# A change to a kernel

A Trainium2 kernel in raw Bass. Each change is traced through the code before it is run; then its result is given, and at the end why.

## The inputs

From the reference program:

~~~python
D_MODEL = 1024
BATCH = 1
SEQ = 256
DEPTH = 2
N_MIXERS = 2
N_POOL_LAYERS = (DEPTH + 1) // 2
N_ATTN_LAYERS = DEPTH // 2
ALPHA = (2.0 * DEPTH) ** 0.25
BETA = (8.0 * DEPTH) ** -0.25
LN_EPS = 1e-5
POOL_WINDOWS = (2, 4, 8, 16)
N_GROUPS = len(POOL_WINDOWS)
GROUP_W = D_MODEL // N_GROUPS
HEAD_DIM = 64
N_HEADS = D_MODEL // (2 * HEAD_DIM)
V_DIM = 2 * HEAD_DIM
D_ATTN = N_HEADS * V_DIM
Q_BLOCK = 128
NUM_BUCKETS = 32
MAX_EXACT = NUM_BUCKETS // 2
MAX_DISTANCE = 128
D_FF = ((int(math.ceil(8 * D_MODEL / 3)) + 255) // 256) * 256
DEPTH_2 = 1
N_HEADS_A = 8
N_HEADS_B = 8
D_A = N_HEADS_A * HEAD_DIM
D_B = N_HEADS_B * HEAD_DIM
N_IDX_HEADS = 8
IDX_DIM = 64
D_RNN = 512
N_RNN_BLOCKS = 8
RNN_BLOCK = D_RNN // N_RNN_BLOCKS
CONV_WIDTH = 4
LRU_C = 8.0
D_FF_2 = 4 * D_MODEL
MOBA_BLOCK = 256
MOBA_TOPK = 3
DSA_MAX_TOPK = 256
N_BUCKETS = 32
N_BRANCHES = 3
N_ATTN_HEADS = N_HEADS_A + N_HEADS_B
EPS = 1e-6
NEG = -1e30
D_IN = sum(IN_SPLITS)
_drawn_inputs = setup_inputs
def setup_inputs(seed=0):
    out = dict(first_inputs(seed))
    for name, value in second_inputs(seed + 1).items():
        if name != "x":
            out[name + "_2"] = value
    return out
def setup_inputs(seed=0):
    import zlib
    import numpy as np
    out = dict(_drawn_inputs(seed))
    spreads = {}
    factors = {'pool_scale': 4.373, 'subln_g': 5.042, 'b_r_2': 8.0, 'b_i_2': 6.576}
    for name, (base, spread) in spreads.items():
        noise = np.random.default_rng([zlib.crc32(name.encode()), seed]).standard_normal(out[name].shape)
        drawn = base * np.exp(spread * noise) if base else spread * noise
        out[name] = __import__('jax').numpy.asarray(drawn.astype(out[name].dtype))
    for name, factor in factors.items():
        out[name] = (out[name] * factor).astype(out[name].dtype)
    return out
~~~

## The kernel

This version passes the check below. Parts that the changes do not touch are left out, as marked.

~~~python
import math
from contextlib import ExitStack
import numpy as np
import concourse.bass as bass
from concourse import mybir
F32 = mybir.dt.float32
F32R = mybir.dt.float32r
ALU = mybir.AluOpType
ACT = mybir.ActivationFunctionType
P = 128
SEQ = 256
NT = SEQ // P
D = 1024
KT = D // P
# ... lines 15 to 20 left out
WINDOWS = (2, 4, 8, 16)
NG = len(WINDOWS)
# ... lines 23 to 30 left out
CT = D_RNN // P
# ... lines 32 to 44 left out
UW = 2048
SLOTS = 3
CH = 256
NCH = DFF // CH
NCH2 = DFF2 // CH
U_FFN = [0, 0]
# ... lines 51 to 65 left out
U_MLP = U_WO2 + 4
U_END = U_MLP + 2 * NCH2
A_MOBA, A_DSA, A_END = 8, 12, 16
# ... lines 69 to 80 left out
    for unit in range(U_QI, U_GATE):
# ... lines 82 to 96 left out
CHUNKS = [(0, 0), (0, 1), (1, 0), (1, 1), (0, 2), (1, 2)]
ROWS = {}
# ... lines 99 to 103 left out
NROWS = _row
# ... lines 105 to 128 left out
def build(nc, t, out):
    with ExitStack() as ctx:
        def sb(name, shape, dt=F32):
            return ctx.enter_context(nc.sbuf_tensor(name, shape, dt))
        def sem(name):
            return ctx.enter_context(nc.semaphore(name))
        raw = [sb(f"raw{s}", [P, UW]) for s in range(SLOTS)]
        w_hi = [sb(f"w_hi{s}", [P, UW], F32R) for s in range(SLOTS)]
        w_lo = [sb(f"w_lo{s}", [P, UW], F32R) for s in range(SLOTS)]
        x = sb("x_rows", [P, NT, D])
        x_both = sb("x_both", [P, KT, 2 * SEQ], F32R)
        x_hi, x_lo = x_both[:, :, 0:SEQ], x_both[:, :, SEQ:2 * SEQ]
        table = sb("table", [P, 16, SEQ])
        gb = sb("gb", [P, 3, D])
        ident = sb("ident", [P, P])
# ... lines 144 to 157 left out
        rstd = sb("rstd", [P, 16])
        minus_half = sb("minus_half", [P, 1])
        nmax = sb("nmax", [P, 2, 2])
# ... lines 161 to 164 left out
        arena = sb("arena", [P, 13728])
        arena_r = sb("arena_r", [P, 6144 + 32], F32R)[:, 32:]
        def view(at, *dims):
            n = int(np.prod(dims))
            v = arena[:, at:at + n]
            if len(dims) == 2:
                v = v.rearrange("p (a b) -> p a b", a=dims[0])
            if len(dims) == 3:
                v = v.rearrange("p (a b c) -> p a b c", a=dims[0], b=dims[1])
            return v
        ffn_e, ffn_t, ffn_h = view(0, 512), view(512, 512), view(1024, 512)
        gate_sum, up_sum = (view(1536 + 512 * i, 2, 256) for i in range(2))
        h_hi, h_lo = ([arena_r[:, at + 1024 * j:at + 1024 * j + 512].rearrange("p (a b) -> p a b", a=2)
# ... lines 178 to 184 stand in the diff
        v1, o1 = view(0, NT, D), view(2048, NT, D)
        qk = [view(4096 + 512 * i, 2, SEQ) for i in range(2)]
        logit, prob_e, prob, prob_t = view(5120, 2, 384), view(5888, 2, 384), view(6656, 2, 384), view(7424, 2, 384)
        v_a, v_b = view(0, NT, 512), view(1024, NT, 512)
        qi, ki, dots = view(2048, 4, SEQ), view(3072, SEQ), view(3328, 2, 384)
        score, work, chosen = view(8192, 384), view(8576, 384), view(8960, 384)
        y_hi = arena_r[:, 0:3072].rearrange("p (b k n) -> p b k n", b=3, k=4)
        y_lo = arena_r[:, 3072:6144].rearrange("p (b k n) -> p b k n", b=3, k=4)
# ... lines 193 to 199 stand in the diff
        vec_dram = nc.dram_tensor("bias_vectors", (24, 384), F32, kind="Internal").ap()
        raw_in = [sem(f"raw_in{s}") for s in range(SLOTS)]
        hi_done = sem("hi_done")
        lo_done = sem("lo_done")
        unit_done = sem("unit_done")
# ... lines 205 to 211 left out
        up2_read = sem("up2_read")
# ... lines 213 to 216 left out
        x_in = [sem(f"x_in{i}") for i in range(NT)]
        small_in = sem("small_in")
# ... lines 219 to 225 left out
        set_done = sem("set_done")
        wri_zero = sem("wri_zero")
        pe_start = sem("pe_start")
# ... lines 229 to 231 left out
        pool_copied = sem("pool_copied")
# ... lines 233 to 236 left out
        s_link = sem("s_link")
        var_ready = sem("var_ready")
# ... lines 239 to 244 stand in the diff
        xf1_ready = sem("xf1_ready")
        x_rounded = sem("x_rounded")
        x_ready = sem("x_ready")
# ... lines 248 to 253 stand in the diff
        lam_prod = sem("lam_prod")
        small_read = sem("small_read")
# ... lines 256 to 291 left out
        def half(h):
            return slice(h * 512, (h + 1) * 512)
# ... lines 294 to 296 left out
        SMALL = 16 * (len(ROWS) + 4)
# ... lines 298 to 304 left out
        def load(eng, unit, slot, parts, waits=True):
            if waits:
                eng.wait_ge(lo_done, unit - (SLOTS - 1))
            for dst, src in parts:
                eng.dma_start(dst, src).then_inc(raw_in[slot], 16)
# ... lines 310 to 319 left out
        def load_ffn(eng, f, between=None):
            u0 = U_FFN[f]
            gate, up, down = t["w_gate"][f], t["w_up"][f], t["w_down"][f]
# ... lines 323 to 341 left out
        def load_mlp(eng):
            up, down = t["w_up_2"], t["w_down_2"]
# ... lines 344 to 354 left out
            load_unit(eng, U_END - 1, by_rows(down, DFF2 // P - 2, 2, 0, D))
        @block.sync
        def _(eng):
# ... lines 358 to 365 stand in the diff
            def load_ln0():
                for r, name in enumerate(("ln_mix_g", "ln_mix_b")):
                    src = t[name].rearrange("a b -> (a b)")[0:D]
                    eng.dma_start(gb[:, r, :], src.partition_broadcast(P)).then_inc(ln0_in, 16)
# ... lines 370 to 403 left out
            for i in range(NT):
                for h in range(2):
                    eng.wait_ge(out_ready, 2 * i + h + 1)
                    eng.dma_start(out[i * P:(i + 1) * P, half(h)], x[:, i, half(h)]).then_inc(stored, 16)
            eng.wait_ge(stored, 2 * 16 * NT)
            eng.wait_ge(vec_out, 16)
        def mm(*a, **k):
            return nc.tensor.matmul(*a, skip_group_check=True, **k)
# ... lines 412 to 415 left out
        def project(slot, outs, hi, lo, nk=KT):
# ... lines 417 to 428 left out
        def project_apart(slot, banks, narrow_first=False, between=None):
            turns = [(part(w_hi, slot, KT), 2 * SEQ), (part(w_lo, slot, KT), SEQ)]
            if narrow_first:
                turns.reverse()
            for n, (w, cols) in enumerate(turns):
                if n and between:
                    between()
                last = apart(banks, w, cols, range(KT), n == 0)
# ... lines 437 to 443 stand in the diff
            eng.wait_ge(lo_done, unit + 1)
            return apart(banks, wlo, SEQ, range(KT), False)
        def first_project(eng, unit, rounds):
# ... lines 447 to 453 stand in the diff
                        last = three(o, whi[:, k, c], wlo[:, k, c], x_hi[:, k, :], x_lo[:, k, :],
                                     (j, k) == (0, 0), k == KT - 1)
            return last
        def row_phase(eng, unit, rounds, begin):
            for j in range(begin, 2):
                eng.wait_ge(lo_done, unit + j + 1)
                if j == 0:
                    eng.wait_ge(x_ready, 4 * rounds + 2)
                rows((unit + j) % SLOTS, acc, x_hi, x_lo, 2 * j, 2, D, False, False).then_inc(unit_done, 1)
            eng.wait_ge(lo_done, unit + 3)
            eng.wait_ge(x_ready, 4 * rounds + 4)
            last_pair(eng, unit + 2, (x_hi, x_lo, 4), (x_hi, x_lo, 6))
        def rows(slot, banks, hi, lo, k0, nk, width, first, final, tiles=range(NT), between=None):
# ... lines 467 to 481 left out
        def last_pair(eng, unit, first, second, ready=None):
# ... lines 483 to 509 left out
        pair45, pair67 = [bank[4], bank[5]], [bank[6], bank[7]]
# ... lines 511 to 514 left out
        def pe_norm(eng, ev, src, quarters):
            for i, h in quarters:
                count, b = quarter(ev, i, h)
                eng.wait_ge(n_ready, count)
                for k in range(4):
                    last = nc.tensor.transpose(b[:, k * P:(k + 1) * P],
                                               src[:, i, (4 * h + k) * P:(4 * h + k + 1) * P], ident[:, :])
                last.then_inc(n_turned, 1)
        def keep_warm(b, n):
            for _ in range(n):
                mm(b[:, 0:P], ident[:, :], ident[:, :], start=True, stop=True)
        def pe_norm_end(eng, ev, src, idle, rounds):
            pe_norm(eng, ev, src, ((0, 0), (0, 1)))
# ... lines 528 to 534 stand in the diff
            def gate_up(i, unit, final=False):
                eng.wait_ge(lo_done, unit + 1)
                eng.wait_ge(gate_read, i + f * NCH)
                project_apart(slots[0], pair45).then_inc(unit_done, 1)
                eng.wait_ge(lo_done, unit + 2)
                eng.wait_ge(up_read, i + f * NCH)
                if final:
                    project(slots[1], two6, x_hi, x_lo).then_inc(unit_done, 1)
                else:
                    project_apart(slots[1], pair67, True).then_inc(unit_done, 1)
            def down(i, unit, slot):
                eng.wait_ge(lo_done, unit + 1)
# ... lines 547 to 553 stand in the diff
            eng.wait_ge(seeded, 8 + 4 * f)
            down(0, u0 + 4, slots[2])
            with eng.Fori(2, NCH - 1) as i:
                unit = i * 3 + (u0 - 1)
                gate_up(i, unit)
                down(i - 1, unit + 2, slots[2])
            end = u0 + 3 * NCH
            gate_up(NCH - 1, end - 4, True)
            eng.wait_ge(lo_done, end - 1)
            eng.wait_ge(h_ready, (f + 1) * NCH - 1)
# ... lines 564 to 571 stand in the diff
                else:
                    project_apart(slot, pair45).then_inc(unit_done, 1)
            def down(i, unit, slot):
                eng.wait_ge(lo_done, unit + 1)
                eng.wait_ge(m_ready, i + 1)
                rows(slot, acc, h_hi[0], h_lo[0], 0, 2, D, False, False).then_inc(unit_done, 1)
# ... lines 578 to 584 stand in the diff
                    unit = i * 6 + (U_MLP + 1 + 2 * j)
                    up(i * 3 + (j + 1), unit, (U_MLP + 1 + 2 * j) % SLOTS)
                    down(i * 3 + j, unit + 1, (U_MLP + 2 + 2 * j) % SLOTS)
            for c in range(NCH2 - 3, NCH2):
                unit = U_MLP + 2 * c - 1
                up(c, unit, unit % SLOTS, c == NCH2 - 1)
# ... lines 591 to 593 left out
            eng.wait_ge(m_ready, NCH2 - 1)
            last_pair(eng, U_END - 2, (h_hi[0], h_lo[0], 0), (h_hi[1], h_lo[1], 0),
                      lambda: eng.wait_ge(m_ready, NCH2))
# ... lines 597 to 721 left out
                project(unit % SLOTS, [bank[6 + j // 2][:, (j % 2) * 256:(j % 2) * 256 + 256] for j in range(4)],
                        y_hi[:, b], y_lo[:, b], nk=4).then_inc(unit_done, 1)
# ... lines 724 to 733 stand in the diff
                for k in range(KT):
                    b, o, g = bank[4 + k // 2], (k % 2) * 256, k // 2
                    last = mm(b[:, o + dst:o + dst + src.stop - src.start], x[:, i, k * P:(k + 1) * P],
                              pool_m[:, g, src], start=(i == 0 and k % 2 == 0), stop=(i == 1))
# ... lines 738 to 745 stand in the diff
                        eng.wait_ge(pool_copied, g + 1)
                        if g % 2 == 0:
# ... lines 748 to 750 left out
                    for k in range(2):
                        last = mm(acc[i][g // 2][:, (g % 2) * 256:(g % 2) * 256 + 256],
                                  pool_d[:, 2 * g + k, i * P:(i + 1) * P], pool_w[:, g, k, :],
# ... lines 754 to 770 stand in the diff
                 lambda: pe_norm(eng, V_NORM, x, ((1, 0), (1, 1))))
            eng.wait_ge(x_ready, 4 * V_NORM + 2)
            rows(U_V % SLOTS, acc, x_hi, x_lo, 0, 2, D, True, False, (1,)).then_inc(unit_done, 1)
            for j in range(1, 4):
                eng.wait_ge(lo_done, U_V + j + 1)
                if j == 2:
                    eng.wait_ge(x_ready, 4 * V_NORM + 4)
                rows((U_V + j) % SLOTS, acc, x_hi, x_lo, 2 * j, 2, D, False, j == 3).then_inc(unit_done, 1)
# ... lines 779 to 797 left out
            eng.wait_ge(x_ready, 4 * O_NORM + 2)
# ... lines 799 to 801 left out
            rows(U_WO % SLOTS, acc, x_hi, x_lo, 0, 2, D, True, False, (1,)).then_inc(unit_done, 1)
# ... lines 803 to 805 left out
            rows((U_WO + 1) % SLOTS, acc, x_hi, x_lo, 2, 2, D, False, False).then_inc(unit_done, 1)
            eng.wait_ge(o_copied, HEADS)
            pe_norm(eng, O_NORM, o1, ((0, 1), (1, 1)))
            eng.wait_ge(proj_copied, HEADS)
            for i in range(NT):
# ... lines 811 to 825 stand in the diff
                r = raw[slot][:, 0:72 * KT].rearrange("p (k c) -> p k c", k=KT)
                return [[(o[:, :, 0:64], r[:, :, 0:64]), (o[:, :, 64:128], r[:, :, 0:64]),
                         (o[:, :, 128:136], r[:, :, 64:72])] for o in (part(w, slot, KT) for w in (w_hi, w_lo))]
            return [[(w[slot][:, :], raw[slot][:, :])] for w in (w_hi, w_lo)]
        def round_unit(eng, unit, slot, landed, fresh=False, indexer=False):
# ... lines 831 to 844 stand in the diff
                round_unit(eng, unit, unit % SLOTS, 32 * (unit // SLOTS + 1), unit < SLOTS, unit == U_KI)
        def v_split(eng, unit):
            if unit < U_END:
                rest_unit(eng, unit, unit % SLOTS, unit == U_KI)
        def s_out_transposed(eng, h):
            count, b = quarter(O_NORM, 0, h)
            eng.wait_ge(n_turned, count)
            nc.scalar.activation(xf[:, 4 * h:4 * h + 4, 0:P], b[:, :].rearrange("p (k t) -> p k t", k=4),
                                 ACT.Identity, scale=sub_gain[:, 0:1]).then_inc(xf0_ready, 1)
        def s_high(eng, ev, i, h):
            eng.wait_ge((xf0_ready, xf1_ready)[i], h + 1)
            q = slice(i * P, (i + 1) * P)
            nc.scalar.activation(x_hi[:, 4 * h:4 * h + 4, q], xf[:, 4 * h:4 * h + 4, q],
                                 ACT.Copy).then_inc(x_rounded, 1)
        def s_round(eng, ev, i, h):
            count, b = quarter(ev, i, h)
            eng.wait_ge(n_turned, count)
            nc.scalar.activation(x_hi[:, 4 * h:4 * h + 4, i * P:(i + 1) * P],
                                 b[:, :].rearrange("p (k t) -> p k t", k=4), ACT.Copy).then_inc(x_rounded, 1)
        def s_rounds(eng, ev, tiles=range(NT)):
            for i in tiles:
                for h in range(2):
                    s_round(eng, ev, i, h)
        def s_seed(eng, n, factor):
            for i in range(NT):
                for h in range(2):
                    eng.wait_ge(n_ready, n + 2 * i + h + 1)
                    nc.scalar.activation(acc[i][h], x[:, i, half(h)], ACT.Copy, scale=factor).then_inc(seeded, 1)
        hidden_rows = ffn_h.rearrange("p (a b) -> p a b", a=2)
        def s_ffn(eng, f):
            u0 = U_FFN[f]
            def tanh_of(i):
                eng.wait_ge(gate_read, i + (f * NCH + 1))
                nc.scalar.activation(ffn_e.rearrange("p (a b) -> p a b", a=2), gate_sum, ACT.Tanh,
                                     scale=0.5).then_inc(tanh_done, 1)
            def round_h(i, before, buf=0):
# ... lines 881 to 883 left out
                nc.scalar.activation(h_hi[buf], hidden_rows, ACT.Copy).then_inc(h_rounded, 1)
# ... lines 885 to 903 left out
        def s_mlp(eng):
            def round_h(i, before, buf=0):
# ... lines 906 to 908 left out
                nc.scalar.activation(h_hi[buf], hidden_rows, ACT.Copy).then_inc(m_rounded, 1)
# ... lines 910 to 951 left out
        def s_copy_unit(eng, unit):
            eng.wait_ge(unit_done, unit + 1)
            both = bank[5 if unit in BANK5 else 4][:, :].rearrange("p (a b) -> p a b", a=2)
            if unit == U_KI:
                nc.scalar.activation(wi_t[:, :], bank[4][0:IDX_HEADS, SEQ:2 * SEQ], ACT.Copy)
                nc.scalar.activation(ki, bank[4][:, 0:SEQ], ACT.Copy).then_inc(proj_copied, 1)
# ... lines 958 to 966 left out
            nc.scalar.activation(dst, both, ACT.Copy).then_inc(proj_copied, 1)
# ... lines 968 to 1001 left out
        def s_merged(eng, h):
            eng.wait_ge(merged_ready, h + 1)
            nc.scalar.activation(x_hi[:, 4 * h:4 * h + 4, :], merged[:, 4 * h:4 * h + 4, :],
                                 ACT.Identity, scale=0.5).then_inc(merged_rounded, 1)
        def s_gates(eng):
            for c in range(6):
                for j in range(3):
                    s_split(eng, U_GATE + 3 * c + j + 2)
                    if (c, j) == (0, 0):
# ... lines 1011 to 1018 left out
                        for i in range(NT):
                            for h in range(2):
                                nc.scalar.activation(acc[i][h], x[:, i, half(h)], ACT.Copy).then_inc(seeded, 1)
                        eng.wait_ge(proj_copied, len(COPIED))
                        nc.scalar.activation(gl, yc, ACT.Square).then_inc(gelu_sq, 1)
                    if (c, j) == (1, 2):
                        eng.wait_ge(ri_sig, CT)
                        for n in range(CT):
                            nc.scalar.activation(rt[:, n, :], gr[:, n, :], ACT.Tanh, scale=lru_c[:, n:n + 1])
                            nc.scalar.activation(ra[:, n, :], gr[:, n, :], ACT.Exp, scale=lru_c[:, n:n + 1])
                            last = nc.scalar.activation(rq[:, n, :], gr[:, n, :], ACT.Exp,
                                                        scale=lru_c[:, CT + n:CT + n + 1])
                        last.then_inc(lru_act, 1)
                        eng.wait_ge(gelu_z, 1)
                        nc.scalar.activation(gl, gl, ACT.Tanh, scale=GELU_B).then_inc(gelu_t, 1)
                    if (c, j) == (2, 2):
                        eng.wait_ge(lru_u2, 1)
                        nc.scalar.activation(rt, rt, ACT.Sqrt, scale=-0.25).then_inc(lru_root, 1)
                    if (c, j) == (4, 0):
                        eng.wait_ge(yc_ready, 1)
                        nc.scalar.activation(y_hi[:, 2], yc, ACT.Copy).then_inc(yc_rounded, 1)
# ... lines 1040 to 1042 left out
                    if j < 2:
# ... lines 1044 to 1046 left out
                        nc.scalar.activation(sig[:, 2 * j:2 * j + 2, :],
                                             bank[4 + j][:, :].rearrange("p (a b) -> p a b", a=2),
                                             ACT.Tanh, scale=0.5).then_inc(gate_act, 1)
            s_merged(eng, 1)
        def s_rms(eng, n, tiles=range(NT)):
            for i in tiles:
                for h in range(2):
                    if n == 0:
                        eng.wait_ge(z_ready, 2 * i + h + 1)
                        src = x[:, i, half(h)]
                    else:
                        quarter_done(eng, 2 + n, U_MLP if n == 1 else U_END, i, h)
                        src = acc[i][h]
                    nc.scalar.activation(sq_scr[:, i, half(h)], src, ACT.Square,
# ... lines 1061 to 1066 stand in the diff
            for name, (row, n) in ROWS.items():
                eng.dma_start(prow[row:row + n, :], t[name]).then_inc(small_in, 16)
# ... lines 1069 to 1074 stand in the diff
                for h in range(2):
                    nc.scalar.activation(acc[i][h], x[:, i, half(h)], ACT.Copy, scale=ALPHA).then_inc(seeded, 1)
            for g in range(NG):
# ... lines 1078 to 1089 stand in the diff
            eng.wait_ge(unit_done, U_V - 2)
            s_round(eng, V_NORM, 0, 0)
            s_split(eng, U_V + 1)
            s_round(eng, V_NORM, 0, 1)
            s_rounds(eng, V_NORM, (1,))
            eng.wait_ge(v_start, 1)
            nc.scalar.activation(sp[:, 2, :], sp[:, 1, :], ACT.Exp, scale=-1.0).then_inc(s_link, 1)
# ... lines 1097 to 1121 left out
            s_split(eng, U_WO + 3)
            s_out_transposed(eng, 1)
            for i in range(NT):
                s_high(eng, O_NORM, i, 1)
            s_split(eng, U_WO + 4)
            s_split(eng, U_FFN[1] + 1)
# ... lines 1128 to 1137 stand in the diff
                s_split(eng, U_WO2 + j + 2)
            s_rms(eng, 1, (0,))
            s_split(eng, U_MLP + 1)
            s_rms(eng, 1, (1,))
            eng.wait_ge(unit_done, U_MLP)
            s_rounds(eng, 5)
# ... lines 1144 to 1152 left out
        V = nc.vector
# ... lines 1154 to 1157 left out
        def variance(out_cols, src, factor, eps):
            V.tensor_scalar(vareps[:, out_cols], src, factor, eps, ALU.mult, ALU.add).then_inc(var_ready, 1)
            var_count[0] += 1
            return var_count[0]
        def v_low(eng, ev, i, h):
            count, b = quarter(ev, i, h)
            eng.wait_ge(x_rounded, count)
            k, q = slice(4 * h, 4 * h + 4), slice(i * P, (i + 1) * P)
            src = xf[:, k, q] if ev == O_NORM else b[:, :].rearrange("p (k t) -> p k t", k=4)
            V.tensor_tensor(x_lo[:, k, q], src, x_hi[:, k, q].bitcast(F32), ALU.subtract).then_inc(x_ready, 1)
        def v_out_tile1(eng, h):
            count, b = quarter(O_NORM, 1, h)
            eng.wait_ge(n_turned, count)
            V.tensor_tensor(xf[:, 4 * h:4 * h + 4, P:SEQ], b[:, :].rearrange("p (k t) -> p k t", k=4),
                            sub_gain[:, 0:1].unsqueeze(2).broadcast_to([P, 4, P]), ALU.mult).then_inc(xf1_ready, 1)
# ... lines 1173 to 1179 left out
        def v_rows(eng, link, i, n, ready):
# ... lines 1181 to 1184 left out
            eng.wait_ge(rstd_ready, n)
            for h in range(2):
                V.scalar_tensor_tensor(x[:, i, half(h)], x[:, i, half(h)], rstd[:, i:i + 1], gb[:, 1, half(h)],
                                       ALU.mult, ALU.add).then_inc(ready, 1)
# ... lines 1189 to 1204 left out
        def v_merged_low(eng, h):
            eng.wait_ge(merged_rounded, h + 1)
            k = slice(4 * h, 4 * h + 4)
            V.scalar_tensor_tensor(x_lo[:, k, :], merged[:, k, :], 0.5, x_hi[:, k, :].bitcast(F32),
                                   ALU.mult, ALU.subtract).then_inc(x_ready, 2)
        def rms_variance(eng, link, n_rms, i):
            eng.wait_ge(ss_ready, 4 * n_rms + 2 * i + 2)
            link(V.tensor_tensor(sumsq[:, i, 2:3], sumsq[:, i, 0:1], sumsq[:, i, 1:2], ALU.add))
            return variance(slice(i, i + 1), sumsq[:, i, 2:3], 1.0 / D, EPS)
        def v_rms_rows(eng, i, n, row, in_psum):
            eng.wait_ge(rstd_ready, n)
            for h in range(2):
                src = acc[i][h] if in_psum else x[:, i, half(h)]
                V.scalar_tensor_tensor(nbuf[:, i, half(h)], src, rstd[:, i:i + 1], gb[:, row, half(h)],
                                       ALU.mult, ALU.mult).then_inc(n_ready, 1)
        def both_halves(o, b):
            return V.tensor_reduce(o, banks8[:, b:b + 2, :].rearrange("p a (h t) -> p a t h", h=2),
                                   mybir.AxisListType.X, ALU.add)
        def v_ffn(eng, f):
            u0 = U_FFN[f]
            def gate_total(i, gate_unit):
                eng.wait_ge(unit_done, gate_unit + 1)
                both_halves(gate_sum, 4).then_inc(gate_read, 1)
            def silu(i):
                eng.wait_ge(tanh_done, i + (f * NCH + 1))
                V.scalar_tensor_tensor(ffn_t, ffn_e, 1.0, gate_sum.rearrange("p a b -> p (a b)"), ALU.add,
                                       ALU.mult).then_inc(silu_done, 1)
            def hidden(i, up_unit, direct=None):
                eng.wait_ge(unit_done, up_unit + 1)
                total = direct
                if direct is None:
                    both_halves(up_sum, 6).then_inc(up_read, 1)
# ... lines 1237 to 1244 left out
            def low(i, buf=0):
                eng.wait_ge(h_rounded, i + (f * NCH + 1))
                V.tensor_tensor(h_lo[buf], ffn_h.rearrange("p (a b) -> p a b", a=2), h_hi[buf].bitcast(F32),
                                ALU.subtract).then_inc(h_ready, 1)
# ... lines 1249 to 1264 left out
            unit = u0 + 3 * NCH - 4
            v_split(eng, unit + 2)
            gate_total(NCH - 1, unit)
            v_split(eng, unit + 3)
            silu(NCH - 1)
            hidden(NCH - 1, unit + 1, bank[6][:, :])
# ... lines 1271 to 1283 stand in the diff
                    eng.wait_ge(m_ready, i)
                V.scalar_tensor_tensor(ffn_h, total, 0.0, other, ALU.max, ALU.mult).then_inc(sq_done, 1)
            def low(i, buf=0):
                eng.wait_ge(m_rounded, i + 1)
                V.tensor_tensor(h_lo[buf], ffn_h.rearrange("p (a b) -> p a b", a=2), h_hi[buf].bitcast(F32),
                                ALU.subtract).then_inc(m_ready, 1)
# ... lines 1290 to 1296 stand in the diff
                    rest_unit(eng, unit + 2, nxt % SLOTS)
                    square(i * 3 + (j + 1), unit)
                    rest_unit(eng, unit + 3, (nxt + 1) % SLOTS)
                    low(i * 3 + (j + 1))
            for c in range(NCH2 - 3, NCH2):
                v_split(eng, U_MLP + 2 * c + 1)
# ... lines 1303 to 1305 left out
        def v_logits(eng, link, a):
# ... lines 1307 to 1313 left out
            for m in range(2):
                slot = a if a < A_MOBA else 8 + 2 * (a - A_MOBA) + m if a < A_DSA else 2 * (a - A_DSA) + m
# ... lines 1316 to 1337 left out
        def v_out_step(eng, a):
# ... lines 1339 to 1342 left out
            else:
                b, pr = (a - A_MOBA) // 4, (a - A_MOBA) % 4
                eng.wait_ge(o_squared, a + 1)
                V.tensor_tensor(y_lo[:, b, pr, :], bank[5][:, 0:SEQ], y_hi[:, b, pr, :].bitcast(F32),
                                ALU.subtract).then_inc(o_copied, 1)
# ... lines 1348 to 1364 left out
        def v_topk_round(eng, link):
# ... lines 1366 to 1368 left out
            for i, c in enumerate(TILE_COLS):
                last = V.match_replace(work[:, c], top8[:, i, :], work[:, c], TAKEN)
# ... lines 1371 to 1377 stand in the diff
                ins = V.scalar_tensor_tensor(o, xc[:, n, tap:tap + 256], col("conv_w_2", 4 * tap + n), o,
                                             ALU.mult, ALU.add)
# ... lines 1380 to 1401 left out
        def v_gates(eng, link):
            for c in range(6):
                half, b = CHUNKS[c]
                for j in range(3):
# ... lines 1406 to 1411 left out
                    if (c, j) == (1, 1):
                        eng.wait_ge(gelu_sq, 1)
                        link(V.tensor_scalar(gl, gl, GELU_A, 1.0, ALU.mult, ALU.add))
                        V.tensor_tensor(gl, gl, yc, ALU.mult).then_inc(gelu_z, 1)
# ... lines 1416 to 1431 left out
                    if (c, j) == (3, 1):
                        V.scalar_tensor_tensor(yc, yc, 0.5, gr, ALU.mult, ALU.mult).then_inc(yc_ready, 1)
                    if (c, j) == (4, 0):
                        eng.wait_ge(yc_rounded, 1)
                        V.tensor_tensor(y_lo[:, 2], yc, y_hi[:, 2].bitcast(F32), ALU.subtract).then_inc(y_ready, 1)
# ... lines 1437 to 1453 left out
                            else:
                                ins.then_inc(merged_ready, 1)
# ... lines 1456 to 1462 stand in the diff
                scale = gb[:, 2, half(h)].rearrange("p (g d) -> p g d", g=2).unsqueeze(2).broadcast_to([P, 2, 2, 256])
                V.tensor_tensor(w, w, scale, ALU.mult).then_inc(pool_scaled, 1)
# ... lines 1465 to 1473 left out
            V.tensor_scalar(sub_gain[:, :], col("subln_g"), 1.0 - LAMBDA_INIT, None, ALU.mult).then_inc(v_start, 1)
# ... lines 1475 to 1491 left out
            def v_out_variance(h):
                eng.wait_ge(o_squared, 4 * h + 4)
                g = slice(4 * h, 4 * h + 4)
                V.tensor_scalar(by_head[0][:, :, g], sumsq[:, :, g], 1.0 / VD, LN_EPS,
                                ALU.mult, ALU.add).then_inc(var_ready, 1)
                var_count[0] += 1
                return var_count[0]
            def v_out_rows(h, n):
                eng.wait_ge(rstd_ready, n)
                eng.wait_ge(o_copied, 4 * h + 4)
                for i in range(NT):
                    o = o1[:, i, half(h)].rearrange("p (h v) -> p h v", h=4)
                    r = by_head[1][:, i, 4 * h:4 * h + 4].unsqueeze(2).broadcast_to([P, 4, VD])
                    V.tensor_tensor(o, o, r, ALU.mult).then_inc(n_ready, 1)
# ... lines 1506 to 1531 left out
            v_low(eng, O_NORM, 0, 1)
            v_out_tile1(eng, 1)
            v_low(eng, O_NORM, 1, 1)
            v_split(eng, U_WO + 3)
            v_split(eng, U_WO + 4)
            v_layernorm(eng, link, 3, lambda i, h: quarter_done(eng, 1, U_FFN[1], i, h), gb_in, 16 * 5,
# ... lines 1538 to 1555 stand in the diff
            v_gates(eng, link)
            v_merged_low(eng, 1)
            for j in range(3):
                v_split(eng, U_WO2 + j + 2)
            eng.wait_ge(gb_in, 16 * 9)
            v_rms_rows(eng, 0, rms_variance(eng, link, 1, 0), 1, True)
            n_rms = rms_variance(eng, link, 1, 1)
# ... lines 1563 to 1569 left out
            for i in range(NT):
                eng.wait_ge(rstd_ready, rms_variance(eng, link, 2, i))
                for h in range(2):
                    V.scalar_tensor_tensor(x[:, i, half(h)], acc[i][h], rstd[:, i:i + 1], gb[:, 0, half(h)],
                                           ALU.mult, ALU.mult).then_inc(out_ready, 1)
        @block.gpsimd
        def _(eng):
            G = nc.gpsimd
            def load_gb(*names_layers):
                for name, k, r in names_layers:
                    src = t[name].rearrange("a b -> (a b)")[k * D:(k + 1) * D]
                    eng.dma_start(gb[:, r, :], src.partition_broadcast(P)).then_inc(gb_in, 16)
            done = [0, 0]
            def ln_root():
                at = slice(done[1], done[1] + 1)
                eng.wait_ge(var_ready, done[0] + 1)
                G.tensor_tensor(rstd[:, at], vareps[:, at], minus_half[:, :], ALU.pow).then_inc(rstd_ready, 1)
                done[0] += 1
            def ln_roots():
# ... lines 1589 to 1602 stand in the diff
            eng.wait_ge(pool_scaled, 2)
            load_gb(("ln_ffn_g", 0, 0), ("ln_ffn_b", 0, 1), ("norm_mix_g_2", 0, 2))
# ... lines 1605 to 1607 left out
            def toeplitz(slot, head, n=2):
# ... lines 1609 to 1613 left out
            eng.wait_ge(pe_start, 3)
            G.memset(wri, 0.0).then_inc(wri_zero, 1)
# ... lines 1616 to 1621 left out
            eng.wait_ge(n_ready, 8)
            load_gb(("ln_mix_g", 1, 0), ("ln_mix_b", 1, 1))
            for h in range(2):
# ... lines 1625 to 1627 left out
                G.tensor_tensor(r, v, minus_half[:, 0:1].unsqueeze(2).broadcast_to([P, NT, 4]), ALU.pow)\
                    .then_inc(rstd_ready, 1)
                done[0] += 1
            ln_roots()
            eng.wait_ge(n_ready, 16)
# ... lines 1633 to 1639 left out
            eng.wait_ge(n_ready, 20)
            load_gb(("final_norm_g_2", 0, 0), ("norm_mlp_g_2", 0, 1))
            eng.wait_ge(x_ready, 20)
            G.memset(xc[:, :, 0:3], 0.0).then_inc(set_done, 1)
# ... lines 1644 to 1670 left out
~~~

## The check

Each version is built for the chip and then run in the instruction-level simulator with its race detector on. The run must end, and the outputs must be finite and agree with the reference within bounds. A version can fail by a data race, a semaphore race, a deadlock, NaN or inf, wrong values, a read of memory that it has not written, or a refusal by the build. The simulator fills memory that was never written with NaN and refuses most reads of bytes that still belong to an earlier tile. The race detector takes semaphore waits and drains, with what follows from them, as order. Queue order serves between TensorE's matmuls and transposes, except in the row-tile case below; on another engine it does not order a compute instruction's write after an earlier compute instruction's read, whatever the distance. It also counts as data races, when nothing orders them, two engines on one PSUM bank and 32-partition quadrant, reads included; two matmuls from different row tiles of one tiling mode into one bank and quadrant; and two Pool instructions in which different Q7 cores both read or both write the same 16 partitions, the cores being counted from each operand's start partition. A wait on an engine's compute instruction covers its earlier compute instructions. Most reads of SBUF or PSUM bytes last written under another tensor's name are refused, padding included.

## Change 1, to the kernel above

~~~diff
--- before.py
+++ after.py
@@ -178,7 +178,8 @@
                        for j in range(2)] for at in (0, 512))
         pool_m, pool_w, pool_d = view(0, NG, 2 * P + REACH), view(2048, NG, 2, 256), view(4096, KT, SEQ)
         onehot, vec, tab = arena[0:33, 12288:12672], arena[0:24, 13056:13440], arena[0:33, 13440:13464]
-        warm = arena[:, 8192:8320]
+        warm, scale_row = arena[:, 8192:8320], arena[0:1, 6144:7168]
+        opener = arena_r[:, 0:512]
         lp, lprod, ones = arena[0:64, 13464:13468], arena[0:64, 13468:13470], arena[0:64, 13472:13600]
         prow = arena[0:NROWS, 13600:13728]
         xf, nbuf = view(8192, KT, SEQ), view(10240, NT, D)
@@ -193,7 +194,7 @@
         xc, conv, yc, wri = view(9344, CT, 260), view(10384, CT, SEQ), view(11408, CT, SEQ), view(12432, 2, CT, P)
         gr, gi, ra, rt = (view(4096 + 1024 * i, CT, SEQ) for i in range(4))
         rq, gl = view(12432, CT, SEQ), view(8192, CT, SEQ)
-        head_scr, sq_scr = view(10240, NT, P), nbuf
+        head_scr, sq_scr = view(10240, NT, P), view(8192, NT, D)
         merged, sig, prod = view(0, KT, SEQ), view(2048, 4, SEQ), view(3072, 4, SEQ)
         banks8 = ctx.enter_context(nc.psum_tensor("bank", [P, 8, 512], F32))
         bank = [banks8[:, i, :] for i in range(8)]
@@ -239,6 +240,7 @@
         rstd_ready = sem("rstd_ready")
         ss_ready = sem("ss_ready")
         z_ready = sem("z_ready")
+        zg_ready = sem("zg_ready")
         n_ready = sem("n_ready")
         n_turned = sem("n_turned")
         xf0_ready = sem("xf0_ready")
@@ -248,6 +250,8 @@
         psum_open = sem("psum_open")
         seeded = sem("seeded")
         scale_in = sem("scale_in")
+        scale_spread = sem("scale_spread")
+        scale_copied = sem("scale_copied")
         ln0_in = sem("ln0_in")
         lam_in = sem("lam_in")
         causal_in = sem("causal_in")
@@ -358,8 +362,6 @@
             eng.dma_start(pool_m, t["c_pool"]).then_inc(pool_m_in, 16)
             for i in range(NT):
                 eng.dma_start(x[:, i, :], t["x"][i * P:(i + 1) * P, :]).then_inc(x_in[i], 16)
-            eng.dma_start(gb[:, 2, :], t["pool_scale"].rearrange("a b -> (a b)").partition_broadcast(P))\
-                .then_inc(scale_in, 16)
             mix = t["pool_w"].rearrange("g (k p) d -> p g k d", p=P)
             for h in range(2):
                 eng.dma_start(pool_w[:, 2 * h:2 * h + 2], mix[:, 2 * h:2 * h + 2]).then_inc(pool_w_in[h], 16)
@@ -437,7 +439,7 @@
             return last
         def first_apart(eng, unit, rounds, banks):
             whi, wlo = (part(w, unit % SLOTS, KT) for w in (w_hi, w_lo))
-            eng.wait_ge(hi_done, unit + 1)
+            eng.wait_ge(hi_done, 2 * unit + 2)
             for h in range(2):
                 eng.wait_ge(x_ready, 4 * rounds + 2 * h + 2)
                 apart(banks, whi, 2 * SEQ, range(4 * h, 4 * h + 4), True)
@@ -447,7 +449,7 @@
             whi, wlo = (part(w, unit % SLOTS, KT) for w in (w_hi, w_lo))
             eng.wait_ge(lo_done, unit + 1)
             for h in range(2):
-                eng.wait_ge(x_ready, 4 * rounds + 2 * h + 2)
+                eng.wait_ge(x_ready, 4 * rounds + h + 3)
                 for j, o in enumerate(two4):
                     for k in range(4 * h, 4 * h + 4):
                         c = slice(j * P, (j + 1) * P)
@@ -528,7 +530,7 @@
             keep_warm(bank[5], idle)
             pe_norm(eng, ev, src, ((1, 0), (1, 1)))
             eng.wait_ge(x_ready, 4 * rounds + 1)
-            keep_warm(bank[4], 5)
+            keep_warm(bank[4], 3)
         def pe_ffn(eng, f, rounds):
             u0 = U_FFN[f]
             slots = [(u0 + 2 + j) % SLOTS for j in range(3)]
@@ -547,7 +549,7 @@
                 eng.wait_ge(h_ready, i + (f * NCH + 1))
                 rows(slot, acc, h_hi[0], h_lo[0], 0, 2, D, False, False).then_inc(unit_done, 1)
             first_apart(eng, u0, rounds, pair45).then_inc(unit_done, 1)
-            eng.wait_ge(hi_done, u0 + 2)
+            eng.wait_ge(hi_done, 2 * u0 + 4)
             project_apart((u0 + 1) % SLOTS, pair67, False,
                           lambda: eng.wait_ge(lo_done, u0 + 2)).then_inc(unit_done, 1)
             gate_up(1, u0 + 2)
@@ -564,8 +566,11 @@
             last_pair(eng, end - 2, (h_hi[0], h_lo[0], 0), (h_hi[1], h_lo[1], 0),
                       lambda: eng.wait_ge(h_ready, (f + 1) * NCH))
         def pe_mlp(eng):
-            def up(i, unit, slot, final=False):
+            def up(i, unit, slot, final=False, fresh=False):
                 eng.wait_ge(lo_done, unit + 1)
+                if fresh:
+                    project_apart(slot, pair67).then_inc(unit_done, 1)
+                    return
                 eng.wait_ge(up2_read, i)
                 if final:
                     project(slot, two4, x_hi, x_lo).then_inc(unit_done, 1)
@@ -578,7 +583,7 @@
             first_apart(eng, U_MLP, 6, pair45).then_inc(unit_done, 1)
             for j in range(3):
                 unit = U_MLP + 1 + 2 * j
-                up(j + 1, unit, unit % SLOTS)
+                up(j + 1, unit, unit % SLOTS, fresh=j == 0)
                 down(j, unit + 1, (unit + 1) % SLOTS)
             with eng.Fori(1, (NCH2 - 1) // 3 - 1) as i:
                 for j in range(3):
@@ -724,10 +729,19 @@
         @block.tensor
         def _(eng):
             eng.wait_ge(set_done, 1)
-            for n in range(4 * KT // 2):
-                c = n % 4 * P
-                last = mm(bank[n // 4][:, c:c + P], warm, warm, start=(c == 0), stop=True)
+            for n in range(4):
+                last = mm(bank[n][:, :], opener[:, 0:P], opener, start=True, stop=True)
             last.then_inc(psum_open, 1)
+            eng.wait_ge(set_done, 3)
+            for _ in range(4):
+                mm(bank[6][:, 0:P], warm, warm, start=True, stop=True)
+            eng.wait_ge(scale_in, 16)
+            for h in range(2):
+                mm(bank[4 + h][:, :], ones[0:1, :], scale_row[:, half(h)], start=True, stop=True)\
+                    .then_inc(scale_spread, 1)
+            for _ in range(3):
+                mm(bank[6][:, 0:P], warm, warm, start=True, stop=True)
+            eng.wait_ge(scale_copied, 2)
             eng.wait_ge(pool_m_in, 16)
             for i, (src, dst) in enumerate(((slice(0, P + REACH), 0), (slice(P + REACH, 2 * P + REACH), P))):
                 eng.wait_ge(x_in[i], 16)
@@ -738,8 +752,15 @@
                     if i and k % 2:
                         last.then_inc(pooled, 1)
             eng.wait_ge(pool_copied, 1)
-            for _ in range(10):
+            for _ in range(3):
                 mm(bank[4][:, 0:P], warm, warm, start=True, stop=True)
+            eng.wait_ge(pool_copied, NG)
+            eng.wait_ge(small_in, SMALL)
+            nc.tensor.transpose(bank[7][:, 0:NROWS], prow, ident[0:NROWS, 0:NROWS]).then_inc(pe_start, 1)
+            eng.wait_ge(set_done, 5)
+            mm(bank[7][0:24, 64:448], tab, onehot, start=True, stop=True).then_inc(pe_start, 1)
+            eng.wait_ge(lam_prod, 1)
+            mm(bank[7][:, 448:450], ones, lprod, start=True, stop=True).then_inc(pe_start, 1)
             for i in range(NT):
                 for g in range(NG):
                     if i == 0:
@@ -754,17 +775,11 @@
                                   start=False, stop=(k == 1))
                     if g % 2:
                         last.then_inc(mixed, 1)
-            eng.wait_ge(small_in, SMALL)
-            nc.tensor.transpose(bank[7][:, 0:NROWS], prow, ident[0:NROWS, 0:NROWS]).then_inc(pe_start, 1)
-            eng.wait_ge(set_done, 4)
-            mm(bank[7][0:24, 64:448], tab, onehot, start=True, stop=True).then_inc(pe_start, 1)
-            eng.wait_ge(lam_prod, 1)
-            mm(bank[7][:, 448:450], ones, lprod, start=True, stop=True).then_inc(pe_start, 1)
             eng.wait_ge(small_read, 4)
-            pe_norm_end(eng, 0, x, 16, 0)
+            pe_norm_end(eng, 0, x, 12, 0)
             pe_ffn(eng, 0, 0)
             pe_norm(eng, V_NORM, x, ((0, 0), (0, 1)))
-            keep_warm(bank[5], 6)
+            keep_warm(bank[5], 3)
             eng.wait_ge(lo_done, U_V + 1)
             eng.wait_ge(x_ready, 4 * V_NORM + 1)
             rows(U_V % SLOTS, acc, x_hi, x_lo, 0, 2, D, True, False, (0,),
@@ -811,15 +826,15 @@
                 for h in range(2):
                     mm(acc[i][h], alpha_ident[:, :], x[:, i, half(h)], start=False, stop=False)
             row_phase(eng, U_WO, 2, 2)
-            pe_norm_end(eng, 3, x, 24, 3)
+            pe_norm_end(eng, 3, x, 13, 3)
             pe_ffn(eng, 1, 3)
-            keep_warm(bank[5], 30)
-            pe_norm_end(eng, 4, nbuf, 14, 4)
+            keep_warm(bank[5], 12)
+            pe_norm_end(eng, 4, nbuf, 12, 4)
             pe_mixer(eng)
             pe_gates(eng)
             eng.wait_ge(seeded, 16)
             row_phase(eng, U_WO2, 5, 0)
-            pe_norm_end(eng, 5, nbuf, 16, 6)
+            pe_norm_end(eng, 5, nbuf, 7, 6)
             pe_mlp(eng)
         def split_views(slot, indexer):
             if indexer:
@@ -831,14 +846,25 @@
             eng.wait_ge(raw_in[slot], landed)
             if not fresh:
                 eng.wait_ge(unit_done, unit - (SLOTS - 1))
-            for o, i in split_views(slot, indexer)[0]:
-                last = nc.scalar.activation(o, i, ACT.Copy)
-            last.then_inc(hi_done, 1)
+            if indexer:
+                for o, i in split_views(slot, indexer)[0]:
+                    last = nc.scalar.activation(o, i, ACT.Copy)
+                last.then_inc(hi_done, 2)
+                return
+            for h in range(2):
+                c = slice(h * UW // 2, (h + 1) * UW // 2)
+                nc.scalar.activation(w_hi[slot][:, c], raw[slot][:, c], ACT.Copy).then_inc(hi_done, 1)
         def rest_unit(eng, unit, slot, indexer=False):
-            eng.wait_ge(hi_done, unit + 1)
-            his, los = split_views(slot, indexer)
-            for (h, _), (o, i) in zip(his, los):
-                last = nc.vector.tensor_tensor(o, i, h.bitcast(F32), ALU.subtract)
+            if indexer:
+                eng.wait_ge(hi_done, 2 * unit + 2)
+                his, los = split_views(slot, indexer)
+                for (h, _), (o, i) in zip(his, los):
+                    last = nc.vector.tensor_tensor(o, i, h.bitcast(F32), ALU.subtract)
+            for h in range(0 if indexer else 2):
+                eng.wait_ge(hi_done, unit * 2 + (h + 1))
+                c = slice(h * UW // 2, (h + 1) * UW // 2)
+                last = nc.vector.tensor_tensor(w_lo[slot][:, c], raw[slot][:, c], w_hi[slot][:, c].bitcast(F32),
+                                               ALU.subtract)
             last.then_inc(lo_done, 1)
         def s_split(eng, unit):
             if unit < U_END:
@@ -1061,6 +1087,7 @@
                                          accum_out=sumsq[:, i, h:h + 1]).then_inc(ss_ready, 1)
         @block.scalar
         def _(eng):
+            eng.dma_start(scale_row, t["pool_scale"]).then_inc(scale_in, 16)
             eng.dma_start(ident[:, :], t["c_ident"]).then_inc(small_in, 16)
             with nc.allow_non_contiguous_dma("256 numbers"):
                 eng.dma_start(lp, t["lam_p"].rearrange("a b -> b a")).then_inc(lam_in, 16)
@@ -1069,6 +1096,8 @@
             for dst, src in ((onehot, t["c_onehot"]), (tab[0:32, 0:8], t["rel_table"]),
                              (tab[0:32, 8:24], t["rel_bias_2"])):
                 eng.dma_start(dst, src).then_inc(small_in, 16)
+            eng.wait_ge(set_done, 4)
+            nc.scalar.activation(nmax[:, 0, 0:1], minus_half[:, :], ACT.Copy)
             eng.wait_ge(psum_open, 1)
             for i in range(NT):
                 eng.wait_ge(x_in[i], 16)
@@ -1078,12 +1107,12 @@
                 eng.wait_ge(pooled, g + 1)
                 nc.scalar.activation(pool_d[:, 2 * g:2 * g + 2, :], bank[4 + g][:, :].rearrange("p (a b) -> p a b", a=2),
                                      ACT.Copy).then_inc(pool_copied, 1)
-            s_split(eng, 0)
             eng.wait_ge(pe_start, 3)
             nc.scalar.activation(par[:, :], bank[7][:, 0:NROWS], ACT.Copy).then_inc(small_read, 1)
             nc.scalar.activation(vec, bank[7][0:24, 64:448], ACT.Copy, scale=1.0 / SM).then_inc(small_read, 1)
             nc.scalar.activation(e_lam[:, :], bank[7][:, 448:450], ACT.Exp).then_inc(small_read, 1)
             nc.scalar.activation(alpha_ident[:, :], ident[:, :], ACT.Copy, scale=ALPHA).then_inc(small_read, 1)
+            s_split(eng, 0)
             s_rounds(eng, 0)
             s_split(eng, 1)
             s_ffn(eng, 0)
@@ -1128,10 +1157,19 @@
             eng.wait_ge(unit_done, U_FFN[1])
             s_rounds(eng, 3)
             s_ffn(eng, 1)
+            def scaled(i):
+                eng.wait_ge(rstd_ready, 11 + i)
+                for h in range(2):
+                    eng.wait_ge(zg_ready, 2 * i + h + 1)
+                    nc.scalar.activation(nbuf[:, i, half(h)], nbuf[:, i, half(h)], ACT.Identity,
+                                         scale=rstd[:, i:i + 1]).then_inc(n_ready, 1)
             s_rms(eng, 0, (0,))
+            scaled(0)
+            s_rms(eng, 0, (1,))
+            s_rounds(eng, 4, (0,))
+            scaled(1)
+            s_rounds(eng, 4, (1,))
             s_split(eng, U_QI + 1)
-            s_rms(eng, 0, (1,))
-            s_rounds(eng, 4)
             s_mixer(eng)
             s_gates(eng)
             for j in range(3):
@@ -1271,13 +1309,13 @@
             low(NCH - 1, 1)
             v_split(eng, unit + 4)
         def v_mlp(eng):
-            def square(i, unit, fresh=False, final=False):
+            def square(i, unit, fresh=False, final=False, b=4):
                 eng.wait_ge(unit_done, unit + 1)
                 if final:
                     eng.wait_ge(relu_done, 1)
                     total, other = bank[4], ffn_e
                 else:
-                    both_halves(gate_sum, 4).then_inc(up2_read, 1)
+                    both_halves(gate_sum, b).then_inc(up2_read, 1)
                     eng.wait_ge(up2_read, i + 1)
                     total = other = gate_sum.rearrange("p a b -> p (a b)")
                 if not fresh:
@@ -1290,7 +1328,13 @@
             v_split(eng, U_MLP + 2)
             square(0, U_MLP, True)
             low(0)
-            with eng.Fori(0, (NCH2 - 1) // 3 - 1) as i:
+            for j in range(3):
+                unit = U_MLP + 1 + 2 * j
+                v_split(eng, unit + 2)
+                square(j + 1, unit, b=4 if j else 6)
+                v_split(eng, unit + 3)
+                low(j + 1)
+            with eng.Fori(1, (NCH2 - 1) // 3 - 1) as i:
                 for j in range(3):
                     unit = i * 6 + (U_MLP + 1 + 2 * j)
                     nxt = U_MLP + 3 + 2 * j
@@ -1371,7 +1415,7 @@
             link(last)
         def v_conv(eng, link, n):
             eng.wait_ge(proj_copied, COPIED[U_XC + 1] + 1)
-            eng.wait_ge(set_done, 5)
+            eng.wait_ge(set_done, 6)
             o = conv[:, n, :]
             link(V.tensor_scalar(o, xc[:, n, 3:259], col("conv_w_2", 12 + n), col("conv_b_2", n), ALU.mult, ALU.add))
             for tap in (2, 1, 0):
@@ -1456,7 +1500,10 @@
         @block.vector
         def _(eng):
             link = Link(eng, v_link)
-            eng.wait_ge(scale_in, 16)
+            for h in range(2):
+                eng.wait_ge(scale_spread, h + 1)
+                V.tensor_copy(gb[:, 2, half(h)], bank[4 + h][:, :]).then_inc(scale_copied, 1)
+            eng.wait_ge(scale_copied, 2)
             for h in range(2):
                 eng.wait_ge(pool_w_in[h], 16)
                 w = pool_w[:, 2 * h:2 * h + 2]
@@ -1538,18 +1585,27 @@
                         U_FFN[1] + 1)
             v_ffn(eng, 1)
             ffn_done = lambda i, h: quarter_done(eng, 2, U_QI, i, h)
+            def with_gain(i, h):
+                V.tensor_tensor(nbuf[:, i, half(h)], x[:, i, half(h)], gb[:, 2, half(h)], ALU.mult)\
+                    .then_inc(zg_ready, 1)
             n = v_statistics(eng, link, 0, ffn_done)
             eng.wait_ge(gb_in, 16 * 7)
             v_rows(eng, link, 0, n, z_ready)
+            eng.wait_ge(z_ready, 1)
+            with_gain(0, 0)
             n = v_statistics(eng, link, 1, ffn_done)
-            n_rms = rms_variance(eng, link, 0, 0)
+            rms_variance(eng, link, 0, 0)
+            eng.wait_ge(z_ready, 2)
+            with_gain(0, 1)
             v_rows(eng, link, 1, n, z_ready)
-            v_rms_rows(eng, 0, n_rms, 2, False)
-            n_rms = rms_variance(eng, link, 0, 1)
+            eng.wait_ge(z_ready, 3)
+            with_gain(1, 0)
+            rms_variance(eng, link, 0, 1)
+            eng.wait_ge(z_ready, 4)
+            with_gain(1, 1)
             v_low(eng, 4, 0, 0)
-            v_rms_rows(eng, 1, n_rms, 2, False)
+            v_low(eng, 4, 0, 1)
             v_low(eng, 4, 1, 0)
-            v_low(eng, 4, 0, 1)
             v_low(eng, 4, 1, 1)
             v_split(eng, U_QI + 1)
             v_mixer(eng, link)
@@ -1589,14 +1645,15 @@
                 for i in range(NT):
                     done[1] = i
                     ln_root()
+            G.memset(opener.bitcast(F32), 1.0).then_inc(set_done, 1)
             G.memset(warm, 1.0).then_inc(set_done, 1)
             G.memset(ones, 1.0).then_inc(set_done, 1)
             G.memset(minus_half[:, :], -0.5).then_inc(set_done, 1)
-            eng.wait_ge(set_done, 3)
+            eng.wait_ge(set_done, 4)
             G.memset(tab[32:33, :], 1.0).then_inc(set_done, 1)
             eng.dma_start(causal[:, :], t["c_causal"]).then_inc(causal_in, 16)
             eng.wait_ge(lam_in, 16)
-            eng.wait_ge(set_done, 4)
+            eng.wait_ge(set_done, 5)
             G.tensor_tensor(lprod, lp[:, 0:4:2], lp[:, 1:4:2], ALU.mult).then_inc(lam_prod, 1)
             ln_roots()
             eng.wait_ge(n_ready, 4)
~~~

### Trace

1. The hunks, in order.
- Views: `scale_row` at arena 6144:7168 on partition 0, `opener` at `arena_r` 0:512, and `sq_scr` moved from `nbuf` (10240) to 8192:10240.
- Three semaphores are new: `zg_ready`, `scale_spread`, `scale_copied`.
- The sync broadcast into `gb[:, 2]` goes. A scalar-queue DMA, two matmuls into banks 4 and 5, and two Vector copies replace it.
- `hi_done` counts two per unit; `first_apart`, `pe_ffn` and `rest_unit` follow.
- `first_project` waits on `4 * rounds + h + 3`.
- Several `keep_warm` counts shrink.
- MLP chunk 1 uses banks 6 and 7; the Vector loop is peeled by one trip.
- TensorE openers become four F32R matmuls, and the three `pe_start` products move before mixing.
- ACT: a warming activation into `nmax`, a later `s_split(eng, 0)`, and `scaled(i)` for the second model's first norm.
- `set_done` gains one increment, and the `v_low` order changes.

2. `set_done` is incremented by Pool only: opener 1, warm 2, ones 3, `minus_half` 4, tab 5, xc 6. TensorE reads `opener` after 1 and `warm` and `ones` after 3. ACT reads `minus_half` after 4. The tab product and Pool's `lprod` use 5, and `v_conv` uses 6. The tab memset starts at partition 32, where core 0 would meet core 2's partitions; Pool's wait for 4 covers all earlier memsets. Each printed count matches.

3. Is `opener` legal? It is a 128x128 stationary and 128x512 moving operand, one bank per output. Its bytes are written through `opener.bitcast(F32)`, in the same tensor and at the same width, and 1.0 is unchanged by rounding. The Trainium skill does not say whether a builder demands an F32R-typed producer, so a small doubt stays. Each opener covers all 512 columns on four quadrants. By the PSUM page of the Trainium skill, a matmul sets the `has_written` bits of its columns, so the ACT seeds in banks 0 to 3 are accumulated onto by `start=False`. ACT waits for `psum_open`, put on the last opener.

4. Pool scale: the DMA fills [1, 1024] at 6144:7168. `pool_w` ends at 4096 and `pool_d` spans 4096:6144, so nothing overlaps. TensorE waits `scale_in` 16; K=1, `ones[0:1, :]` by 512 columns gives one bank for each half. Vector waits `scale_spread` h+1, copies, then waits `scale_copied` 2 before reading `gb[:, 2]`. TensorE warms only bank 6 meanwhile and waits `scale_copied` 2 before pooling into bank 4. Pool's later load of row 2 waits `pool_scaled` 2. No bank is shared at one time.

5. Do the moved `pe_start` products hit bank 7 early? Pooling's last copy of bank 7 is `pool_copied` 4, and `eng.wait_ge(pool_copied, NG)` precedes the transpose. Could they deadlock? They need `small_in`, `set_done` 5 and `lam_prod`, from DMAs and Pool, neither waiting on mixing. ACT issues its DMAs before its new wait. `s_split(eng, 0)` now follows `small_read`, whose chain needs Vector only for `scale_copied`, its first work. A Vector that stops on split 0 therefore blocks nothing in that chain.

6. `hi_done`: unit 0 raises it to 1, 2; unit u to 2u+1, 2u+2. The indexer unit adds 2 at its last copy. `rest_unit` waits 2u+1 for columns 0:1024 and 2u+2 for 1024:2048. `pe_ffn` needs unit u0+1 complete: 2(u0+1)+2 = `2 * u0 + 4`. Writing the first half of `w_lo` needs the slot's old reader finished; ACT waited `unit_done` before that half's `hi_done`. `raw` is reloaded only after `lo_done`, on the second half. Other waiters of `hi_done` could stand only in left-out lines.

7. `sq_scr` at 8192:10240 overlaps `xf`, `score`, `gl` and the start of `xc` (9344). In the n=0 pass, are old `xf` readers done? The O_NORM reads fed a projection, LN 3 and an FFN whose results ACT now waits for. Pool's `memset(xc[:, :, 0:3])` lands on 9344 and three further rows. It waits `x_ready` 20, which needs the last `x_rounded`, issued by ACT after both n=0 squares. In the n=1 pass, the readers of `gl` and `xc` precede `merged_ready`, on which the waited `row_phase` depends. This access is closed too.

8. The scaled norm. Variances number 9 and 10 for the layernorm tiles, 11 and 12 for the RMS tiles (two each for LN 0, V_NORM, O_NORM, LN 3 make 8). `scaled(i)` waits 11+i, which matches. Vector gives z1, z2, zg1, tile-1 statistics, then waits `ss_ready` 2. ACT gives that from `s_rms` on tile 0 without needing `scaled`. Variance 11 and zg2 follow, so `scaled(0)` runs. Vector's z3, z4, zg3 then meet ACT's tile-1 squares, and variance 12 and zg4 follow. `s_rounds(eng, 4, (0,))` needs only tile 0's transposes, for which `n_ready` 17 and 18 suffice. No cycle appears. Root 12 rewrites `rstd[:, 1]` only after `v_rows` for tile 1 released z4, so its reader is finished.

9. Could `n_ready` suffer from two incrementing engines? Vector's sixteen increments precede zg1 on one queue, and ACT waits zg before adding 17 to 20. Pool's load of `gb` rows 0 and 1 at 20 therefore follows the `v_rows` reads. Each `nbuf` half is written by Vector, scaled in place by ACT after zg, and transposed after `n_ready`.

10. `v_low` now runs (0,0), (0,1), (1,0), (1,1). `first_project` at h=0 waits 19: k 0 to 3 of both tiles are ready. At h=1 it waits 20, all four. For the earlier order, +3 and +4 also cover both. Bank 4 is warmed only after 17, exactly as before the change, and the shorter warm-up alters no access order.

11. MLP: chunk 0 in banks 4/5, chunk 1 (unit U_MLP+1) in banks 6/7. `first_apart` waited `x_ready` 28, so norm readers of 6/7 are done. Chunk 2 waits `up2_read` 2, after squares 0 and 1; chunk 3 waits 3. The Vector prologue uses `b=6` for j=0 and 4 for j=1, 2. Its loop then begins at i=1, chunk 4, unit U_MLP+7, as TensorE's `Fori(1, ...)` does. The last trip and the tail are unchanged. `gate_sum` is rewritten only after `low`, which waited ACT's rounding of the previous square.

12. The early `nmax` write precedes `small_read` on ACT, so later Vector use of `nmax` is ordered. No SBUF tensor grows. The riskiest new access is `sq_scr` over `xc`, closed by `eng.wait_ge(x_ready, 20)`. What remains is builder doubt over the bitcast memset and possible `hi_done` waits in unseen lines; neither shows a failure. The forecast is a pass.

Verdict before the run: it passes the check (chance of passing: 83 in 100).

### Result

The version passed the check. It also gave the right result on a Trainium2 chip.

## Why change 1 passed

A near version failed with a data race:

~~~text
RaceCondition: Single-core race (core 0)
READ(x_both) without proper synchronization with prior op WRITE(x_both) which is Activation instruction #334, but this READ is only synchronized with Activation instructions through #333.
Prior Instruction I-5400 : ACT Activation wait:S[n_turned]>=19 out=[dt.float32r@x_both_set+128:[[4096, 128], [512, 4], [1, 128]]] in=[dt.float32@bank_set+2560:[[4096, 128], [1, 512]], 0, 1, 0] func=ActivationFunctionType.Copy  update:S[x_rounded]++1
[cut]
~~~

From that version to this one:

~~~diff
--- before.py
+++ after.py
@@ -450,5 +450,5 @@
             eng.wait_ge(lo_done, unit + 1)
             for h in range(2):
-                eng.wait_ge(x_ready, 4 * rounds + 2 * h + 2)
+                eng.wait_ge(x_ready, 4 * rounds + h + 3)
                 for j, o in enumerate(two4):
                     for k in range(4 * h, 4 * h + 4):
~~~

The easiest place to break was the first projection of the second mixer. This change moves `v_low(eng, 4, 0, 1)` ahead of `v_low(eng, 4, 1, 0)`. With `rounds` 4, `x_ready` 17 and 18 now stand for both halves of tile 0, 19 for (1,0) and 20 for (1,1).

At h=0 `first_project` reads k 0 to 3 of `x_hi[:, k, :]` and `x_lo[:, k, :]`, all 256 columns, so it needs (0,0) and (1,0). `eng.wait_ge(x_ready, 4 * rounds + h + 3)` gives 19, then 20 for h=1.

The near version kept `4 * rounds + 2 * h + 2`, which is 18 at h=0. That sufficed for the old order, where (1,0) came second. In the new order `v_low` (0,1) waits only for the eighteenth rounding, so `x_ready` 18 does not cover the nineteenth. In the printed ACT order `scaled(1)` stands just before that rounding, and TensorE had waited for it through `n_ready` 20 in `pe_norm`, which fits an order that reaches only ACT #333. The message names unordered write #334: `n_turned` 19, offset 128, four rows of 128 columns. Those are tile 1, k 0 to 3 of `x_hi`. The wait counts come from the code, and the rule that a read must be ordered after its writer comes from the message. Other queues were ordered as the code's waits require, and the run raised nothing there.

The trace in hindsight. Step 10 decided it: it listed the new `v_low` order and matched 19 and 20 to the halves that `first_project` reads. The closing step ranked `sq_scr` over `xc` as riskiest, while the near run broke at the wait of step 10. 

The pass settles the doubt of step 3 about the bitcast memset feeding F32R matmuls, and the doubt of step 6 about `hi_done` waits in left-out lines. The chip run gave the right result as well. Step 10's remark on bank 4 rested partly on the left-out body of `quarter`. The input and bank offsets in the message (2560, which is bank 5) agree with tile 1's first half not using bank 4.

To carry over. When a change reorders the producers behind one counting semaphore, recompute for each consumer which pieces its threshold now stands for, and compare them with the exact slices it reads.
